# A change to a kernel

A Trainium2 kernel in raw Bass. Each change is traced through the code before it is run; then its result is given, and at the end why.

## The inputs

From the reference program:

~~~python
D_MODEL = 2048
BATCH = 1
SEQ = 256
DEPTH = 1
CTX_LEN = 256
GRID_W = 64
N_BRANCH = 4
BRANCH_W = D_MODEL // N_BRANCH
GROUP_W = 128
N_GROUPS = BRANCH_W // GROUP_W
N_IN_SLICES = 8
IN_W = N_IN_SLICES * BRANCH_W
POOL_WINDOWS = (2, 4, 8, 16)
CHUNK = 128
CONV_W = 4
LRU_C = 8.0
NA_HEADS = N_GROUPS
NA_HEAD_DIM = GROUP_W
NA_WIN_R = 8
NA_WIN_C = 16
D_FF = -(-(8 * D_MODEL) // (3 * 256)) * 256
EPS = 1e-6
NEG_INF = -1e30
kernel_name = "hybrid_pool_sgu_rglru_natten_gated_merge"
_drawn_inputs = setup_inputs
def setup_inputs(seed: int = 0) -> dict:
    key = jax.random.key(seed)
    ks = jax.random.split(key, 32)
    f32 = jnp.float32
    D = D_MODEL
    def nrm(k, shape, std):
        return jax.random.normal(k, shape, f32) * std
    a_c = jax.random.uniform(ks[21], (DEPTH, 2, BRANCH_W), f32, 0.9, 0.999)
    a_base = a_c ** (1.0 / LRU_C)
    return {
        "x": nrm(ks[0], (BATCH, SEQ, D), 1.0),
        "c": nrm(ks[1], (BATCH, D), 1.0),
        "ctx": nrm(ks[2], (BATCH, CTX_LEN, D), 1.0),
        "c_ctx": nrm(ks[3], (D,), 1.0),
        "w_mod": nrm(ks[4], (DEPTH, D, 6 * D), 0.5 * D ** -0.5),
        "b_mod": nrm(ks[5], (DEPTH, 6 * D), 0.02),
        "g_mix": 1.0 + nrm(ks[6], (DEPTH, D), 0.02),
        "g_ffn": 1.0 + nrm(ks[7], (DEPTH, D), 0.02),
        "g_final": 1.0 + nrm(ks[8], (D,), 0.02),
        "w_in": nrm(ks[9], (DEPTH, D, IN_W), D ** -0.5),
        "w_pool": nrm(ks[10], (DEPTH, N_GROUPS, GROUP_W, GROUP_W), GROUP_W ** -0.5),
        "pool_scale": 1.0 + nrm(ks[11], (DEPTH, BRANCH_W), 0.1),
        "gmlp_ln_g": 1.0 + nrm(ks[12], (DEPTH, BRANCH_W), 0.02),
        "w_sp": nrm(ks[13], (DEPTH, N_GROUPS, CHUNK, CHUNK), CHUNK ** -0.5),
        "b_sp": 1.0 + nrm(ks[14], (DEPTH, N_GROUPS, CHUNK), 0.1),
        "conv_w": nrm(ks[15], (DEPTH, CONV_W, BRANCH_W), CONV_W ** -0.5),
        "conv_b": nrm(ks[16], (DEPTH, BRANCH_W), 0.02),
        "w_rg": nrm(ks[17], (DEPTH, 2, N_GROUPS, GROUP_W, GROUP_W), GROUP_W ** -0.5),
        "b_rg": nrm(ks[18], (DEPTH, 2, BRANCH_W), 0.1),
        "w_ig": nrm(ks[19], (DEPTH, 2, N_GROUPS, GROUP_W, GROUP_W), GROUP_W ** -0.5),
        "b_ig": nrm(ks[20], (DEPTH, 2, BRANCH_W), 0.1),
        "lru_lam": jnp.log(a_base) - jnp.log1p(-a_base),
        "rpb": nrm(ks[22], (DEPTH, NA_HEADS, 2 * NA_WIN_R - 1, 2 * NA_WIN_C - 1), 0.1),
        "w_branch": nrm(ks[23], (DEPTH, N_BRANCH, BRANCH_W, D), BRANCH_W ** -0.5),
        "w_gate": nrm(ks[24], (DEPTH, D, N_BRANCH, D), D ** -0.5),
        "w_out": nrm(ks[25], (DEPTH, D, D), D ** -0.5),
        "w_ffn_gate": nrm(ks[26], (DEPTH, D, D_FF), D ** -0.5),
        "w_ffn_up": nrm(ks[27], (DEPTH, D, D_FF), D ** -0.5),
        "w_ffn_down": nrm(ks[28], (DEPTH, D_FF, D), D_FF ** -0.5),
    }
def setup_inputs(seed=0):
    import zlib
    import numpy as np
    out = dict(_drawn_inputs(seed))
    spreads = {}
    factors = {'g_mix': 5.79,
     'g_ffn': 33.597,
     'g_final': 23.021,
     'pool_scale': 14.576,
     'gmlp_ln_g': 67.16,
     'b_sp': 14.015,
     'b_rg': 23.971,
     'b_ig': 20.673,
     'rpb': 200.0,
     'conv_b': 10.387}
    for name, (base, spread) in spreads.items():
        noise = np.random.default_rng([zlib.crc32(name.encode()), seed]).standard_normal(out[name].shape)
        drawn = base * np.exp(spread * noise) if base else spread * noise
        out[name] = __import__('jax').numpy.asarray(drawn.astype(out[name].dtype))
    for name, factor in factors.items():
        out[name] = (out[name] * factor).astype(out[name].dtype)
    return out
~~~

## The kernel

This version passes the check below. Parts that the changes do not touch are left out, as marked.

~~~python
from contextlib import ExitStack
import numpy as np
import concourse.bass as bass
from concourse import mybir
F32 = mybir.dt.float32
F32R = mybir.dt.float32r
ALU = mybir.AluOpType
ACT = mybir.ActivationFunctionType
AX_X = mybir.AxisListType.X
P = 128
D = 2048
T = 256
KT = D // P
BW = 512
G4 = BW // P
# ... lines 16 to 20 left out
GRID = 64
WIN_R, WIN_C = 8, 16
POOL_WINDOWS = (2, 4, 8, 16)
PAD = 8
ZW = T + 2 * PAD
CONV = 4
LW = T + CONV
EPS = 1e-6
MASKED = -1e30
NDR = 7
PITCH = 128
START = [("mod", q, j) for q in range(2) for j in range(16)]
for _i in range(4):
    START += [("keys", _i // 2, _i % 2)] + [("mod", 2 + _i // 2, _i % 2 * 8 + j) for j in range(8)]
START += [("keys", q, j) for q in (2, 3) for j in range(2)]
STARTED = len(START)
START_RING = 6
WHOLE = {p for p, (kind, q, j) in enumerate(START) if kind == "mod" and q < 2 and j % 8 in (2, 4, 6)}
MOD_TURN = [26, START.index(("mod", 1, 15)) + 4, START.index(("mod", 2, 15)) + 4, STARTED - 4]
def after_turn(q, steps):
    return STARTED - 1 if q == 3 else MOD_TURN[q] + steps
WIN0 = STARTED - 8
MIX0 = WIN0 + 8 * 8
BLK = NB * 8 + NB * 2
OUT0 = MIX0 + 4 * BLK
FFN0 = OUT0 + 4 * 8
LOOP0 = FFN0 + 16
LAST0 = LOOP0 + (FC - 1) * 24
S_POOL, S_U, S_V, S_LRU, S_LG, S_Q, S_K, S_VAL = range(8)
WIN_ORDER = (S_K, S_VAL, S_Q, S_LRU, S_POOL, S_V, S_U, S_LG)
PA_BMOD, PA_GMIX, PA_GFFN = 0, 96, 112
# ... lines 52 to 62 stand in the diff
    def did(self, ins):
        ins.then_inc(self.sem, 1)
        self.n += 1
        return ins
    def wait(self, back=0):
        n = self.n - back
        self.eng.wait_ge(self.sem, n if self.i is None else n + self.i * self.per)
    def enter(self, i, first, per):
        self.i, self.per, self.n0 = i, per, self.n
        self.n -= first * per
    def leave(self, first, count):
        assert self.n + first * self.per - self.n0 == self.per, (self.n + first * self.per - self.n0, self.per)
        self.i = None
        self.n = self.n0 + count * self.per
def build(nc, x, c, ctx, c_ctx, w_mod, b_mod, g_mix, g_ffn, g_final, w_in, w_pool, pool_scale,
          gmlp_ln_g, w_sp, b_sp, conv_w, conv_b, w_rg, b_rg, w_ig, b_ig, lru_lam, rpb,
          w_branch, w_gate, w_out, w_ffn_gate, w_ffn_up, w_ffn_down, cst, rc, out):
    ctxs = ExitStack()
    with ctxs:
        def sb(name, shape, dt=F32):
            return ctxs.enter_context(nc.sbuf_tensor(name, shape, dt))
        def sem(name):
            return ctxs.enter_context(nc.semaphore(name))
        RAW = sb("RAW", [P, RING, PC])
        HI = sb("HI", [P, RING, PC], F32R)
        LO = sb("LO", [P, RING, PC], F32R)
        H = sb("H", [P, 2, KT, 2, T], F32R)
        HX = H[:, 1, :, :, :]
        Y = H[:, 0, :, :, :]
        HID = H[:, 0, 0:G4, :, :]
# ... lines 93 to 97 left out
        PB = sb("PB", [P, PB_N])
# ... lines 99 to 105 left out
        MR = sb("MR", [P, 2, BW])
        ACCM = sb("ACCM", [P, 2, BW])
        RSTD = ACCM[:, 0, 0:T]
        ATT = sb("ATT", [P, 8704])
# ... lines 110 to 113 left out
        KTT = ATT[:, 0:2048].rearrange("p (h t) -> p h t", h=G4)
        VAL = ATT[:, 2048:4096].rearrange("p (s n) -> p s n", s=4)
        QT = ATT[:, 4096:5120].rearrange("p (h t) -> p h t", h=G4)
        TB = ATT[:, 5120:6656].rearrange("p (h j n) -> p h j n", h=G4, j=6)
# ... lines 118 to 120 left out
        LT = ATT[:, 4096:8192].rearrange("p (u a e) -> p u a e", u=2, a=4)
# ... lines 122 to 125 left out
        BR = sb("BR", [P, 12896])
# ... lines 127 to 130 left out
        LP = BR[:, 0:2080].rearrange("p (g s w) -> p g s w", g=G4, s=2)
        LG = BR[:, 2080:3104]
        RC = BR[:, 2080:3104].rearrange("p (g t) -> p g t", g=G4)
        U = BR[:, 3104:4128].rearrange("p (g t) -> p g t", g=G4)
        V = BR[:, 4128:5152].rearrange("p (s n) -> p s n", s=2)
        ZP = BR[:, 5152:6240].rearrange("p (g w) -> p g w", g=G4)
        Z = BR[:, 6240:7264].rearrange("p (b e) -> p b e", b=2)
        YF = BR[:, 7264:8288].rearrange("p (g t) -> p g t", g=G4)
        PR = BR[:, 6240:8288].rearrange("p (u e) -> p u e", u=4)
        SW = BR[:, 8288:11360].rearrange("p (m n) -> p m n", m=24)
        WSPT = BR[:, 11360:11872].rearrange("p (g n) -> p g n", g=G4)
        LNG = BR[:, 11872:12384]
        BSP = BR[:, 12384:12896]
        HS = BR[:, 11360:11616]
# ... lines 145 to 161 left out
        toeplitz = nc.dram_tensor("toeplitz_rows", [NB * NDR * GRID * PITCH], F32, kind="Internal").ap()
# ... lines 163 to 169 left out
        def s(name):
            if name not in S:
                S[name] = sem(name)
            return S[name]
# ... lines 174 to 181 left out
        def _(sp):
# ... lines 183 to 197 left out
            tokens = (ctx[0, 0:P, :], ctx[0, P:T, :], x[0, 0:P, :], x[0, P:T, :])
            for p, (kind, q, j) in enumerate(START):
# ... lines 200 to 206 left out
            for n, sl in enumerate(WIN_ORDER):
# ... lines 208 to 259 left out
]
            for dst, r0, src in rows:
                n = src.shape[0]
                pool.dma_start(dst[r0:r0 + n, :], src).then_inc(s("rows_in"), 16)
# ... lines 264 to 271 left out
            for i, (m0, src) in enumerate(((0, w_pool[0]), (4, w_sp[0]), (8, w_rg[0].rearrange("a g p n -> (a g) p n")),
                                           (16, w_ig[0].rearrange("a g p n -> (a g) p n")))):
                n = src.shape[0]
                pool.dma_start(SW[:, m0:m0 + n, :], src.rearrange("m p n -> p m n")).then_inc(s("small_in"), 16)
            pool.dma_start(LNG, gmlp_ln_g.to_broadcast([P, BW])).then_inc(s("small_in"), 16)
            pool.dma_start(BSP, b_sp.rearrange("a g n -> a (g n)").to_broadcast([P, BW])).then_inc(s("small_in"), 16)
            pool.dma_start(RC.rearrange("p g t -> p (g t)"), rc.rearrange("(a n) -> a n", a=1).to_broadcast([P, 4 * T]))\
                .then_inc(s("small_in"), 16)
            pool.wait_ge(s("toeplitz_out"), 16)
            for half in range(2):
                for h in range(NB):
                    src = bass.AP(toeplitz.tensor, (h * NDR + 1 - half) * GRID * PITCH + GRID - 1,
                                  [[PITCH - 1, GRID], [GRID * PITCH, 6], [1, GRID]])
                    pool.dma_start(TB[half * GRID:(half + 1) * GRID, h, :, :], src).then_inc(s("tb_in"), 16)
# ... lines 286 to 302 left out
        def _(act):
# ... lines 304 to 317 left out
            def input_context(q):
# ... lines 319 to 322 left out
                for k in (2 * q, 2 * q + 1):
                    i = act.activation(XT[:, 0, k, :], XT[:, 0, k, :], ACT.Identity, scale=A1[:, k, 1:2], bias=MC1[:, k, 1:2])
# ... lines 325 to 329 left out
            def start(p):
# ... lines 331 to 335 left out
                if p == 13:
                    act.wait_ge(s("ssq"), 4)
                    act.activation(ST[:, 4:8], ST[:, 0:4], ACT.Sqrt, bias=EPSC[:, 0:1], scale=1.0 / D).then_inc(s("rms"), 1)
# ... lines 339 to 343 left out
                for q in range(4):
                    for part in range(2):
                        done = START.index(("mod", q, 8 * part + 7))
# ... lines 347 to 362 left out
            def evac_win(n):
# ... lines 364 to 371 left out
                elif sl == S_Q:
                    i = act.activation(flat(ATT[:, 4096:5120]), pair(0), ACT.Copy, scale=float(P) ** -0.5)
                elif sl == S_LRU:
                    for g in range(G4):
                        i = act.activation(LP[:, g, :, 2:2 + T], ps[:, 4 + g, :].rearrange("p (s t) -> p s t", s=2), ACT.Copy)
                elif sl == S_POOL:
                    for b in range(2):
                        i = act.activation(ZP[:, 2 * b:2 * b + 2, PAD:PAD + T],
# ... lines 380 to 384 left out
                else:
                    act.wait_ge(s("pooled"), 1)
                    i = act.activation(flat(LG), pair(2), ACT.Copy)
                i.then_inc(s("win_read"), 1)
# ... lines 389 to 397 left out
            def straight(w):
                if w % 8 == 3 and 8 < w < 68:
                    evac_win(w // 8 - 1)
                if w == 18:
# ... lines 402 to 404 left out
                    act.activation(LRC[:, 1, :], LRC[:, 0, :], ACT.Exp, scale=-1.0).then_inc(s("explam"), 1)
# ... lines 406 to 409 left out
                if w == 55:
                    act.wait_ge(s("v_stats"), 1)
                    act.activation(ST[:, 32:34], ST[:, 28:32].rearrange("p (t e) -> p t e", e=2)[:, :, 1], ACT.Sqrt,
                                   bias=EPSC[:, 0:1]).then_inc(s("v_std"), 1)
                for half, w0 in enumerate((ATT_A, ATT_B)):
                    if w == w0 + 4:
                        for u in range(4):
                            act.wait_ge(s("row_max"), 4 * half + u + 1)
                            act.activation(PR[:, u, :], ps[:, 4 + u, :], ACT.Exp, bias=ST[:, 8 + u:9 + u],
                                           accum_out=ST[:, 12 + u:13 + u]).then_inc(s("exps"), 1)
                    if w == w0 + 11:
                        for u in range(4):
                            act.wait_ge(s("p_turned"), 4 * half + u + 1)
                            if half:
                                act.wait_ge(s("att_av"), 2)
                            act.activation(PT[:, u // 2, :, u % 2 * P:u % 2 * P + P],
                                           ps[:, 4 + u, :].rearrange("p (j t) -> p j t", j=4), ACT.Copy).then_inc(s("pt"), 1)
                    if w == w0 + 16:
                        for hh in range(2):
                            act.wait_ge(s("att_av"), 2 * half + hh + 1)
                            act.wait_ge(s("h_last_read"), 1)
                            act.activation(Y[:, 12 + 2 * half + hh, 0, :], ps[:, 4 + 2 * hh, 0:T], ACT.Copy).then_inc(s("att_hi"), 1)
                if w == SMALL_MM + 4:
                    act.wait_ge(s("pool_mm"), 1)
                    for g in range(G4):
                        act.activation(Y[:, g, 0, :], ps[:, 4 + g // 2, g % 2 * T:g % 2 * T + T], ACT.Copy,
                                       scale=PB[:, PB_PS + g:PB_PS + g + 1]).then_inc(s("pool_hi"), 1)
                if w == SMALL_MM + 5:
                    act.wait_ge(s("sgu_float"), 1)
                    act.activation(Y[:, 4:8, 0, :], YF, ACT.Copy).then_inc(s("sgu_hi"), 1)
                if w == 70:
                    act.wait_ge(s("gelu_arg"), 1)
                    act.activation(S4[:, 3, :], S4[:, 3, :], ACT.Sigmoid, scale=2.0 * (2.0 / np.pi) ** 0.5).then_inc(s("gelu_sig"), 1)
                for g in range(G4):
                    if w == LRU_0 + LRU_STEP * g + 4:
                        for d in range(2):
                            n = 2 * g + d
                            act.wait_ge(s("lru_mm"), n + 1)
                            if g:
                                act.wait_ge(s("lru_scan"), 2 * g - 1 + d)
                            else:
                                act.wait_ge(s("att_out"), 4)
                            col = d * 4 + g
                            act.activation(LT[:, d, 0, :], ps[:, 4 + 2 * d, :], ACT.Sigmoid, bias=PB[:, PB_BR + col:PB_BR + col + 1]).then_inc(s("lru_r"), 1)
                            act.activation(LT[:, d, 1, :], ps[:, 5 + 2 * d, :], ACT.Sigmoid, bias=PB[:, PB_BI + col:PB_BI + col + 1]).then_inc(s("lru_i"), 1)
                    if w == LRU_0 + LRU_STEP * g + 5:
                        for d in range(2):
                            n = 2 * g + d
                            col = d * 4 + g
                            act.wait_ge(s("lru_r"), n + 1)
                            act.activation(LT[:, d, 2, :], LT[:, d, 0, :], ACT.Tanh, scale=LRC[:, 6, col:col + 1]).then_inc(s("lru_t"), 1)
                            act.activation(LT[:, d, 3, :], LT[:, d, 0, :], ACT.Exp, scale=LRC[:, 7, col:col + 1]).then_inc(s("lru_e"), 1)
# ... lines 462 to 468 stand in the diff
                if w in (75, 83, 91, 99):
                    gate(0, (w - 75) // 8, 2 * ((w - 75) // 8 % 2))
            for w in range(8, 104):
                high((WIN0 + w) // 4, w % 4)
                straight(w)
            with act.Fori(1, 4) as f:
                for w in range(BLK):
                    high(f * (BLK // 4) + (MIX0 + w) // 4, w % 4)
                    if w in (11, 19, 27, 35):
                        n = (w - 11) // 8
                        gate(f, n, 2 * (n % 2))
            def merged_high(f):
                act.wait_ge(s("merge_add"), 4 * f + 4)
                act.wait_ge(used, MIX0 + 3 * BLK + 32 + 4)
                act.activation(HX[:, 4 * f:4 * f + 4, 0, :], MG[:, f, :].rearrange("p (k t) -> p k t", k=4), ACT.Copy)\
                    .then_inc(s("mg_hi"), 1)
            for f in range(4):
                merged_high(f)
            for b in range(8):
                act.wait_ge(s("x_turned_again"), b + 1)
                act.activation(XM[:, b % 4 * 4:b % 4 * 4 + 4, b // 4 * P:b // 4 * P + P],
                               ps[:, 4 + b % 4, :].rearrange("p (k t) -> p k t", k=4), ACT.Copy).then_inc(s("xm_set"), 1)
            def square(n):
                act.wait_ge(s("xm_new"), n + 1)
                if n:
                    act.wait_ge(s("sq_used"), n)
                act.activation(SQ, XM[:, 4 * n:4 * n + 4, :], ACT.Square).then_inc(s("sq"), 1)
            for n in range(4):
# ... lines 497 to 503 left out
            act.activation(RSTD[:, :], ps[:, 6, 0:T], ACT.Sqrt, bias=EPSC[:, 0:1], scale=1.0 / D).then_inc(s("rms2"), 1)
            high(FFN0 // 4, 1)
            for q in range(8):
                b = MG[:, q // 2, q % 2 * 512:q % 2 * 512 + 512]
                act.wait_ge(s("h2_scaled"), q + 1)
                for t in range(2):
                    k = 2 * q + t
                    i = act.activation(b[:, t * T:t * T + T], b[:, t * T:t * T + T], ACT.Identity, bias=MC2[:, KT + k:KT + k + 1])
# ... lines 512 to 548 left out
            act.activation(ST[:, 10:12], ST[:, 8:10], ACT.Sqrt, bias=EPSC[:, 0:1], scale=1.0 / D).then_inc(s("rms3"), 1)
            act.wait_ge(s("rstd3"), 1)
            for half in range(2):
                cols = slice(half * D // 2, (half + 1) * D // 2)
                act.activation(OTOK[:, 0, cols], OTOK[:, 0, cols], ACT.Copy, scale=ST[:, 10:11]).then_inc(s("rows_done0"), 1)
        @block.vector
        def _(dve):
            own = Own(dve, own_v)
            tt, ts, stt = dve.tensor_tensor, dve.tensor_scalar, dve.scalar_tensor_tensor
            def first_low(p):
                dve.wait_ge(hi_done, p + 1)
                tt(LO[:, p % RING, :], raw_first(p), HI[:, p % RING, :], ALU.subtract).then_inc(lo_done, 2 if p + 1 in WHOLE else 1)
            def low(p, j):
                dve.wait_ge(hi_done, p + 1)
                tt(LO[:, j % RING, :], RAW[:, j % RING, :], HI[:, j % RING, :], ALU.subtract).then_inc(lo_done, 1)
# ... lines 564 to 573 left out
            tt(SCF[:, :, :], ps[:, 6, 0:2 * KT].rearrange("p (w k) -> p w k", w=2),
# ... lines 575 to 577 left out
            tt(SC[:, :, 2:4], SCF[:, :, :].rearrange("p w k -> p k w"), SC[:, :, 0:2], ALU.subtract).then_inc(s("sc_lo"), 1)
            def mod1_columns(q):
# ... lines 580 to 583 left out
                own.did(tt(mc, rows[:, :, :, 0:2], bias.unsqueeze(3).to_broadcast([P, 2, 4, 2]), ALU.add)); own.wait()
                own.did(tt(mc, rows[:, :, :, 2:4], mc, ALU.add)); own.wait()
                stt(A1[:, 4 * q:4 * q + 4, :], MC1[:, KT + 4 * q:KT + 4 * q + 4, :], 1.0,
                    PA[:, PA_GMIX + 4 * q:PA_GMIX + 4 * q + 4].unsqueeze(2).to_broadcast([P, 4, 2]), ALU.add, ALU.mult)\
                    .then_inc(s("mod1_ready"), 1)
                dve.wait_ge(s("mod1_ready"), q + 1)
            def input_float(q):
# ... lines 591 to 593 left out
                for k in (2 * q, 2 * q + 1):
                    i = ts(XT[:, 1, k, :], XT[:, 1, k, :], A1[:, k, 0:1], MC1[:, k, 0:1], ALU.mult, ALU.add)
                i.then_inc(s("h_float"), 1)
            def input_low(q):
                dve.wait_ge(s("h_hi"), q + 1)
                tt(H[:, :, 2 * q:2 * q + 2, 1, :], XT[:, :, 2 * q:2 * q + 2, :], H[:, :, 2 * q:2 * q + 2, 0, :],
                   ALU.subtract).then_inc(s("h_lo"), 1)
            def start(p):
# ... lines 602 to 611 left out
                if 14 <= p < 18:
                    k = p - 14
                    ts(XTOK[:, k, :], XTOK[:, k, :], ST[:, 4 + k:5 + k], None, ALU.mult).then_inc(s("rows_scaled"), 1)
# ... lines 615 to 634 left out
            own.did(dve.memset(LP[:, :, :, 2 + T:LW], 0.0))
            own.did(dve.memset(ZP[:, :, 0:PAD], 0.0))
            own.did(dve.memset(ZP[:, :, PAD + T:ZW], 0.0))
            def split_low(hi_sem, n, lo, src, hi_ap, done):
                dve.wait_ge(s(hi_sem), n)
                tt(lo, src, hi_ap, ALU.subtract).then_inc(s(done), 1)
            def mod_tile(g, k, acc):
                if isinstance(g, int) and g < EARLY:
                    src = MR[:, k % 2, :]
                    dve.wait_ge(s(f"mod_landed{k % 2}"), g * (KT // 2 * 16) + 16 * (k // 2 + 1))
                else:
                    src = MR4[:, k % 4, :]
                    dve.wait_ge(s(f"mod4_landed{k % 4}"), g * (KT // 4 * 16) + 16 * (k // 4 + 1 - EARLY * KT // 4))
                if k:
                    dve.wait_ge(s("mod_used"), g * KT + (k + 2))
                    i = stt(acc, src, SCF[:, 0, k:k + 1], acc, ALU.mult, ALU.add)
                else:
                    i = ts(acc, src, SCF[:, 0, k:k + 1], None, ALU.mult)
                i.then_inc(s("mod_used"), 1)
            def mod_columns(g, bank):
                dve.wait_ge(s("mod_turned"), g + 1)
                sums = MC2[:, bass.ds(g * 4, 4)]
                own.did(dve.reduce_sum(sums, ps[:, bank, :].rearrange("p (k n) -> p k n", k=4), AX_X))
                own.wait()
                tt(sums, sums, PA[:, bass.ds(g * 4 + 32, 4)], ALU.add).then_inc(s("mod_read"), 1)
            def straight(w):
                if MOD2_0 <= w < MOD2_0 + EARLY * KT:
                    mod_tile((w - MOD2_0) // 16, (w - MOD2_0) % 16, ACCM[:, (w - MOD2_0) // 16 % 2, :])
                if w in (47, 63):
                    mod_columns((w - 47) // 16, 0)
                if w == 20:
                    dve.wait_ge(s("explam"), 1)
                    own.did(ts(LRC[:, 2, :], LRC[:, 1, :], 2.0, None, ALU.add)); own.wait()
                    own.did(dve.reciprocal(LRC[:, 2, :], LRC[:, 2, :])); own.wait()
                    own.did(tt(LRC[:, 2, :], LRC[:, 2, :], LRC[:, 1, :], ALU.mult)); own.wait()
                    own.did(tt(LRC[:, 3, :], LRC[:, 2, :], LRC[:, 2, :], ALU.mult)); own.wait()
                    own.did(ts(LRC[:, 4, :], LRC[:, 3, :], 1.0 / 17, 1.0 / 15, ALU.mult, ALU.add)); own.wait()
                    for d in (13, 11, 9, 7, 5, 3, 1):
                        own.did(tt(LRC[:, 4, :], LRC[:, 4, :], LRC[:, 3, :], ALU.mult)); own.wait()
                        own.did(ts(LRC[:, 4, :], LRC[:, 4, :], 1.0 / d, None, ALU.add)); own.wait()
                    own.did(stt(LRC[:, 4, :], LRC[:, 4, :], 2.0, LRC[:, 2, :], ALU.mult, ALU.mult)); own.wait()
                    own.did(ts(LRC[:, 5, :], PB[:, PB_LAM:PB_LAM + 8], -1.0, 0.0, ALU.mult, ALU.max)); own.wait()
# ... lines 677 to 683 stand in the diff
                for half, w0 in enumerate((ATT_A, ATT_B)):
                    if w == w0 + 4:
                        for u in range(4):
                            dve.wait_ge(s("scores"), 4 * half + u + 1)
                            dve.reduce_max(ST[:, 8 + u:9 + u], ps[:, 4 + u, :], AX_X, negate=True).then_inc(s("row_max"), 1)
                    if w == w0 + 6:
                        for u in range(4):
                            dve.wait_ge(s("exps"), 4 * half + u + 1)
                            own.did(dve.reciprocal(ST[:, 12 + u:13 + u], ST[:, 12 + u:13 + u]))
                        own.wait()
                        for u in range(4):
                            ts(PR[:, u, :], PR[:, u, :], ST[:, 12 + u:13 + u], None, ALU.mult).then_inc(s("probs"), 1)
                    if w == w0 + 17:
                        for hh in range(2):
                            split_low("att_hi", 2 * half + hh + 1, Y[:, 12 + 2 * half + hh, 1, :], ps[:, 4 + 2 * hh, 0:T],
                                      Y[:, 12 + 2 * half + hh, 0, :], "att_out")
                if w == 54:
                    dve.wait_ge(s("win_read"), 6)
                    for t in range(2):
                        own.did(dve.bn_stats(ST[:, 16 + 6 * t:22 + 6 * t], V[:, t, :]))
                    own.wait()
                    for t in range(2):
                        own.did(dve.bn_aggr(ST[:, 28 + 2 * t:30 + 2 * t], ST[:, 16 + 6 * t:22 + 6 * t]))
                    own.wait()
                    dve.memset(ST[:, 53:54], 0.0).then_inc(s("v_stats"), 1)
                if w == 56:
                    dve.wait_ge(s("v_std"), 1)
                    own.did(dve.reciprocal(ST[:, 32:34], ST[:, 32:34])); own.wait()
                    for t in range(2):
                        own.did(ts(V[:, t, :], V[:, t, :], ST[:, 28 + 2 * t:29 + 2 * t], ST[:, 32 + t:33 + t], ALU.subtract, ALU.mult))
                    own.wait()
# ... lines 715 to 741 stand in the diff
                    g3 = S4[:, 3, :]
                    own.did(tt(g3, LG, LG, ALU.mult)); own.wait()
                    own.did(ts(g3, g3, 0.044715, 1.0, ALU.mult, ALU.add)); own.wait()
                    tt(g3, g3, LG, ALU.mult).then_inc(s("gelu_arg"), 1)
                if w == 72:
                    dve.wait_ge(s("gelu_sig"), 1)
                    tt(LG, LG, S4[:, 3, :], ALU.mult).then_inc(s("gelu_made"), 1)
                    dve.wait_ge(s("gelu_made"), 1)
                if w == SMALL_MM + 5:
                    dve.wait_ge(s("pool_mm"), 1)
                    for g in range(G4):
                        if g == 0:
                            dve.wait_ge(s("pool_hi"), 4)
                        stt(Y[:, g, 1, :], ps[:, 4 + g // 2, g % 2 * T:g % 2 * T + T], PB[:, PB_PS + g:PB_PS + g + 1],
                            Y[:, g, 0, :], ALU.mult, ALU.subtract).then_inc(s("pool_lo"), 1)
                if w == SMALL_MM + 4:
                    dve.wait_ge(s("pool_mm"), 1)
                    dve.wait_ge(s("sgu_mm"), 1)
                    for t in range(2):
                        own.did(tt(YF[:, :, t * P:t * P + P], ps[:, 6 + t, :].rearrange("p (g t) -> p g t", g=4),
                                   BSP.rearrange("p (g t) -> p g t", g=4), ALU.add))
                    own.wait()
                    tt(YF, YF, U, ALU.mult).then_inc(s("sgu_float"), 1)
                if w == SMALL_MM + 6:
                    split_low("sgu_hi", 1, Y[:, 4:8, 1, :], YF, Y[:, 4:8, 0, :], "sgu_lo")
                for g in range(G4):
                    if w == LRU_0 + LRU_STEP * g + 6:
                        z = Z[:, g % 2, :]
                        for d in range(2):
                            n = 2 * g + d
                            R, I, TH, EA = (LT[:, d, k, :] for k in range(4))
# ... lines 773 to 800 stand in the diff
                if w in [LRU_0 - 3 + LRU_STEP * g for g in range(G4)]:
                    g = (w - (LRU_0 - 3)) // LRU_STEP
                    z = Z[:, g % 2, :].rearrange("p (s t) -> p s t", s=2)
                    dve.wait_ge(s("win_read"), 4)
                    if g == 0:
                        dve.wait_ge(s("pooled"), 1)
                    if g >= 2:
                        dve.wait_ge(s("lru_w"), 2 * (g - 1))
                    own.did(ts(z, LP[:, g, :, 0:T], PB[:, PB_CW + g:PB_CW + g + 1], PB[:, PB_CB + g:PB_CB + g + 1], ALU.mult, ALU.add))
                    for k in range(1, CONV):
                        own.wait()
                        i = stt(z, LP[:, g, :, k:k + T], PB[:, PB_CW + 4 * k + g:PB_CW + 4 * k + g + 1], z, ALU.mult, ALU.add)
                        if k < CONV - 1:
                            own.did(i)
                        else:
                            i.then_inc(s("conv"), 1)
            def merge(f, n, b):
                dve.wait_ge(used, f * BLK + (MIX0 + 34 + 2 * n + 4))
                dve.wait_ge(s("gate_read"), f * 4 + (n + 1))
                m = flat(MG[:, f, :]) if isinstance(f, int) else MG[:, bass.ds(f, 1), :].rearrange("p o (b e) -> p (o b) e", b=2)
                if n == 0:
                    tt(m, pair(b), flat(S4[:, n, :]), ALU.mult).then_inc(s("merge_read"), 1)
                    dve.wait_ge(s("merge_read"), f * 4 + (n + 1))
                    dve.memset(ST[:, 54:55], 0.0).then_inc(s("merge_add"), 1)
                else:
                    tt(flat(S4[:, n, :]), pair(b), flat(S4[:, n, :]), ALU.mult).then_inc(s("merge_read"), 1)
                    dve.wait_ge(s("merge_read"), f * 4 + (n + 1))
                    dve.wait_ge(s("merge_add"), f * 4 + n)
                    tt(m, m, flat(S4[:, n, :]), ALU.add).then_inc(s("merge_add"), 1)
            for w in range(8, 104):
                low(WIN0 + w, w % 4)
# ... lines 832 to 838 left out
            with dve.Fori(1, 4) as f:
                own.enter(f, 1, 3)
                for w in range(BLK):
# ... lines 842 to 844 left out
                    if w in (6, 21, 34):
                        mod_columns(f * 3 + (6, 21, 34).index(w) - 1, 4)
# ... lines 847 to 864 left out
            def a2():
                dve.wait_ge(s("mod_read"), 12)
                stt(A2[:, :], MC2[:, 2 * KT:3 * KT], 1.0, PA[:, PA_GFFN:PA_GFFN + KT], ALU.add, ALU.mult).then_inc(s("a2"), 1)
            def residual(n):
# ... lines 869 to 871 left out
                for k in range(4):
                    o = pair(2 * (n % 2))[:, k // 2, k % 2 * T:k % 2 * T + T]
                    i = stt(XM[:, 4 * n + k, :], o, MC2[:, 4 * n + k:4 * n + k + 1], XM[:, 4 * n + k, :], ALU.mult, ALU.add)
# ... lines 875 to 895 left out
            for q in range(8):
                for t in range(2):
                    k = 2 * q + t
                    i = stt(MG[:, q // 2, (q % 2 * 2 + t) * T:(q % 2 * 2 + t + 1) * T], XM[:, k, :], A2[:, k:k + 1], RSTD[:, :],
# ... lines 900 to 905 left out
            def ffn_gated(m, last):
                dve.wait_ge(s("ffn_sig"), m + 1)
                tt(flat(TG), pair(0), flat(SG), ALU.mult).then_inc(s("ffn_gate_read"), 1)
            def hidden(m, last):
                dve.wait_ge(used, last + 1 + 4)
                dve.wait_ge(s("ffn_gate_read"), m + 1)
                tt(flat(HD), pair(2), flat(TG), ALU.mult).then_inc(s("hid_float"), 1)
            def hidden_low(m):
                dve.wait_ge(s("hid_hi"), m + 1)
                tt(HID[:, :, 1, :], HD.rearrange("p (k t) -> p k t", k=4), HID[:, :, 0, :], ALU.subtract).then_inc(s("hid_lo"), 1)
            def down(m, n, last):
                dve.wait_ge(used, last + 1 + 4)
                dve.wait_ge(s("down_read"), m * 4 + (n + 1))
                tt(flat(ACC[:, n, :]), pair(4 + 2 * (n % 2)), flat(ACC[:, n, :]), ALU.add).then_inc(s("down_read"), 1)
# ... lines 920 to 943 left out
            def final_add(n):
                for k in range(4):
                    kk = 4 * n + k
                    i = own.did(stt(XM[:, kk, :], ACC[:, n, k * T:k * T + T], g2[:, kk:kk + 1], XM[:, kk, :], ALU.mult, ALU.add))
            def final_down(n):
                dve.wait_ge(used, LAST0 + 2 * n + 2 + 4)
                for k in range(4):
                    kk = 4 * n + k
                    i = stt(XM[:, kk, :], ps[:, 4 + 2 * (n % 2) + k // 2, k % 2 * T:k % 2 * T + T], g2[:, kk:kk + 1], XM[:, kk, :],
                            ALU.mult, ALU.add)
                i.then_inc(s("xf_new"), 1)
            def final_rows(n):
                for t in range(2):
                    i = 2 * n + t
                    dve.wait_ge(s("sqf"), i + 1)
                    tt(OTOK[:, t, n * BW:(n + 1) * BW], ps[:, i % 4, :], GFB[:, n * BW:(n + 1) * BW], ALU.mult).then_inc(s("y_read"), 1)
            for w in range(8):
                low(LAST0 + w, w)
                if w == 3:
# ... lines 963 to 967 left out
                    own.did(tt(g2, g2, PA[:, 80:96], ALU.add))
# ... lines 969 to 995 left out
            for half in range(2):
                cols = slice(half * D // 2, (half + 1) * D // 2)
                ts(OTOK[:, 1, cols], OTOK[:, 1, cols], ST[:, 11:12], None, ALU.mult).then_inc(s("rows_done1"), 1)
        @block.tensor
        def _(pe):
            mm = pe.matmul
            def turn(o, src, start=True):
                n = src.shape[0]
                return mm(o, src, IDENT[0:n, 0:n], start=start, stop=True, is_transpose=True, skip_group_check=True)
# ... lines 1005 to 1021 left out
            def piece_rows(p, j, lhs, outs, k0, first, last):
                ready(p)
                for t in range(2):
                    wh, wl = HI[:, j % RING, t * BW:(t + 1) * BW], LO[:, j % RING, t * BW:(t + 1) * BW]
                    for q, o in enumerate(outs):
# ... lines 1027 to 1031 left out
            def halves(b):
                return lambda f: (ps[:, b + f // 2, f % 2 * T:f % 2 * T + T], f % 2 == 0)
# ... lines 1034 to 1047 left out
            def start(p):
# ... lines 1049 to 1065 left out
                if p in MOD_TURN:
                    q = MOD_TURN.index(p)
# ... lines 1068 to 1074 left out
            for p, (kind, q, j) in enumerate(START):
# ... lines 1076 to 1089 left out
                else:
                    ready(p)
                    for t in range(2):
                        for w, part in enumerate((HI, LO)):
# ... lines 1094 to 1102 left out
            def straight(w):
                if w in (44, 60):
                    g = (w - 44) // 16
                    pe.wait_ge(s("win_read"), (5, 7)[g])
# ... lines 1107 to 1109 left out
                if w == 18:
                    pe.wait_ge(s("small_in"), 16 * 7)
                    for g in range(G4):
                        i = turn(ps[:, 2, g * P:g * P + P], SW[:, 4 + g, :], start=g == 0)
                    i.then_inc(s("wsp_turned"), 1)
                for half, w0 in enumerate((ATT_A, ATT_B)):
                    if w == w0:
                        pe.wait_ge(s("win_read"), 4)
# ... lines 1118 to 1121 left out
                        for u in range(4):
# ... lines 1123 to 1125 left out
                            mm(o[:, T:2 * T], IDENT, TB[:, h, 2 - 2 * t:6 - 2 * t, :], start=False, stop=True,
                               skip_group_check=True).then_inc(s("scores"), 1)
                    if w == w0 + 7:
                        for u in range(4):
                            pe.wait_ge(s("probs"), 4 * half + u + 1)
                            for j in range(4):
                                i = turn(ps[:, 4 + u, j * P:j * P + P], PR[:, u, j * P:j * P + P], start=j == 0)
                            i.then_inc(s("p_turned"), 1)
                    if w == w0 + 12:
                        for hh in range(2):
                            h = 2 * half + hh
                            pe.wait_ge(s("pt"), 4 * half + 2 * hh + 2)
                            for j in range(4):
                                i = mm(ps[:, 4 + 2 * hh, 0:T], VAL[:, j, h * P:h * P + P], PT[:, hh, j, :], start=j == 0,
                                       stop=j == 3, skip_group_check=True)
                            i.then_inc(s("att_av"), 1)
                if w == SMALL_MM:
                    pe.wait_ge(s("att_out"), 4)
                    pe.wait_ge(s("pooled"), 1)
                    for g in range(G4):
                        i = mm(ps[:, 4 + g // 2, g % 2 * T:g % 2 * T + T], SW[:, g, :], YF[:, g, :], start=g % 2 == 0,
                               stop=True, skip_group_check=True)
                    i.then_inc(s("pool_mm"), 1)
                    pe.wait_ge(s("vn"), 2)
                    pe.wait_ge(s("wspt"), 1)
                    for t in range(2):
                        for g in range(G4):
                            i = mm(ps[:, 6 + t, g * P:g * P + P], V[:, t, g * P:g * P + P], WSPT[:, g, :], start=g == 0,
                                   stop=True, skip_group_check=True)
                    i.then_inc(s("sgu_mm"), 1)
                for g in range(G4):
                    if w == LRU_0 + LRU_STEP * g:
                        pe.wait_ge(s("conv"), g + 1)
                        pe.wait_ge(s("pool_lo"), 4)
                        pe.wait_ge(s("sgu_float"), 1)
                        if g:
                            pe.wait_ge(s("lru_i"), 2 * g)
                        for d in range(2):
                            mm(ps[:, 4 + 2 * d, :], SW[:, 8 + 4 * d + g, :], Z[:, g % 2, :], start=True, stop=True)
                            mm(ps[:, 5 + 2 * d, :], SW[:, 16 + 4 * d + g, :], Z[:, g % 2, :], start=True, stop=True)\
                                .then_inc(s("lru_mm"), 1)
            win_wait = {2: 1, 3: 2, 4: 3, 5: 1, 6: 5, 7: 6}
            for n, sl in enumerate(WIN_ORDER):
                if n == 0:
                    continue
                if n == 1:
                    pe.wait_ge(s("mrow"), 8)
                if n in win_wait:
                    pe.wait_ge(s("win_read"), win_wait[n])
                if n == 5:
                    pe.wait_ge(s("wspt"), 1)
                for j in range(8):
                    p = WIN0 + 8 * n + j
                    k0, first, last = 2 * j, j == 0, j == 7
                    if sl == S_LRU:
                        piece(p, j, both, banks(4), k0, first, last)
                    elif sl == S_VAL:
                        piece_rows(p, j, turned_tokens, [ps[:, 4 + q, :] for q in range(4)], k0, first, last)
                    elif sl == S_V:
                        piece_rows(p, j, lambda k, q: turned_tokens(k, 2 + q), [ps[:, 2 + q, :] for q in range(2)], k0, first, last)
                    else:
# ... lines 1187 to 1198 left out
            for n in range(NB):
                if n < 2:
                    pe.wait_ge(s("win_read"), 7 + n)
# ... lines 1202 to 1214 left out
            with pe.Fori(1, 4) as f:
                base = MIX0 + f * BLK
                for n in range(NB):
# ... lines 1218 to 1221 left out
                    for w in gate_group(base, n):
                        if w in (2, 17, 30):
                            i = (2, 17, 30).index(w) - 1
# ... lines 1225 to 1241 left out
            def sum_squares(n, name, count, first, last):
                pe.wait_ge(s(name), count)
                for k in range(4):
                    i = mm(ps[:, 6, 0:T], ONES[:, :], SQ[:, k * T:k * T + T], start=first and k == 0, stop=last and k == 3,
# ... lines 1246 to 1312 left out
def shape_constants():
# ... lines 1314 to 1319 left out
    t = np.arange(T)
    rc = [1.0 / (np.clip(t + w // 2, 0, T) - np.clip(t - w // 2, 0, T)) for w in POOL_WINDOWS]
    return cst, np.concatenate(rc).astype(np.float32)
def kernel(**inputs):
# ... lines 1324 to 1332 left out
    args.append(nc.dram_tensor("out_0", (1, T, D), F32, kind="ExternalOutput").ap())
# ... lines 1334 to 1336 left out
~~~

## The check

Each version is built for the chip and then run in the instruction-level simulator with its race detector on. The run must end, and the outputs must be finite and agree with the reference within bounds. A version can fail by a data race, a semaphore race, a deadlock, NaN or inf, wrong values, a read of memory that it has not written, or a refusal by the build. The simulator fills memory that was never written with NaN and refuses most reads of bytes that still belong to an earlier tile.

## Change 1, to the kernel above

~~~diff
--- before.py
+++ after.py
@@ -52,11 +52,11 @@
 PB_PS, PB_CW, PB_CB, PB_BR, PB_BI, PB_LAM = 0, 4, 20, 24, 32, 40
 PB_N = 48
 CST_MASK, CST_N = 128, 192
-ATT_A, ATT_B = 32, 49
-SMALL_MM = 67
+ATT_A, ATT_B = 29, 46
+SMALL_MM = 64
 MOD2_0, EARLY, MOD_TILES = 24, 3, 3 * KT
 MOD_AT = [[t for t in range(MOD_TILES) if 2 + t * (BLK - 2) // MOD_TILES == w] for w in range(BLK)]
-LRU_0, LRU_STEP = 72, 5
+LRU_0, LRU_STEP = 69, 6
 class Own:
     def __init__(self, eng, sem):
         self.eng, self.sem, self.n, self.i, self.per = eng, sem, 0, None, 0
@@ -462,7 +462,7 @@
                     if w == LRU_0 + LRU_STEP * g + 7:
                         for d in range(2):
                             act.wait_ge(s("lru_w"), 2 * g + d + 1)
-                            act.activation(LT[:, d, 3, :], LT[:, d, 3, :], ACT.Sqrt, scale=4.0).then_inc(s("lru_s"), 1)
+                            act.activation(LT[:, d, 2, :], LT[:, d, 2, :], ACT.Sqrt).then_inc(s("lru_s"), 1)
                     if w == LRU_0 + LRU_STEP * g + 9:
                         act.wait_ge(s("lru_float"), g + 1)
                         act.activation(Y[:, 8 + g, 0, :], HS, ACT.Copy).then_inc(s("lru_hi"), 1)
@@ -677,7 +677,7 @@
                     own.did(tt(LRC[:, 5, :], LRC[:, 5, :], LRC[:, 4, :], ALU.add)); own.wait()
                     own.did(ts(LRC[:, 6, :], LRC[:, 5, :], 4.0, None, ALU.mult))
                     own.did(ts(LRC[:, 7, :], LRC[:, 5, :], -8.0, None, ALU.mult))
-                if w == 30:
+                if w == 26:
                     dve.wait_ge(s("tb_in"), 16 * 8)
                     tt(TB.rearrange("p h j n -> p (h j) n"), TB.rearrange("p h j n -> p (h j) n"),
                        CST[:, CST_MASK:CST_MASK + GRID].unsqueeze(1).to_broadcast([P, 24, GRID]), ALU.add).then_inc(s("tb"), 1)
@@ -715,27 +715,21 @@
                     dve.wait_ge(s("small_in"), 16 * 7)
                     for t in range(2):
                         tt(V[:, t, :], V[:, t, :], LNG, ALU.mult).then_inc(s("vn"), 1)
-                if w == 58:
-                    dve.wait_ge(s("win_read"), 5)
-                    dve.wait_ge(s("small_in"), 16 * 7)
-                    dve.wait_ge(s("p_turned"), 8)
-                    A, B = Z[:, 0, :], Z[:, 1, :]
-                    for g, win in enumerate(POOL_WINDOWS):
-                        src, o, lo_, hi_ = ZP[:, g, :], 1, 1, ZW
-                        dst = A
-                        own.did(tt(dst[:, 1:ZW], ZP[:, g, 0:ZW - 1], ZP[:, g, 1:ZW], ALU.add))
-                        own.wait()
-                        a, b = 1, ZW
-                        step = 1
-                        cur = dst
-                        while 2 * step < win:
-                            nxt = B if cur is A else A
-                            own.did(tt(nxt[:, a + step:b - step], cur[:, a:b - 2 * step], cur[:, a + 2 * step:b], ALU.add))
-                            own.wait()
-                            a, b, step, cur = a + step, b - step, 2 * step, nxt
-                        own.did(tt(YF[:, g, :], cur[:, PAD:PAD + T], RC[:, g, :], ALU.mult))
-                        own.wait()
-                    tt(YF, YF, ZP[:, :, PAD:PAD + T], ALU.subtract).then_inc(s("pooled"), 1)
+                if 57 <= w < 57 + G4:
+                    g, win = w - 57, POOL_WINDOWS[w - 57]
+                    if g == 0:
+                        dve.wait_ge(s("win_read"), 5)
+                        dve.wait_ge(s("small_in"), 16 * 7)
+                        dve.wait_ge(s("p_turned"), 8)
+                    cur, nxt = Z[:, 0, :], Z[:, 1, :]
+                    own.did(tt(cur[:, 1:ZW], ZP[:, g, 0:ZW - 1], ZP[:, g, 1:ZW], ALU.add)); own.wait()
+                    a, b, step = 1, ZW, 1
+                    while 2 * step < win:
+                        own.did(tt(nxt[:, a + step:b - step], cur[:, a:b - 2 * step], cur[:, a + 2 * step:b], ALU.add)); own.wait()
+                        a, b, step, cur, nxt = a + step, b - step, 2 * step, nxt, cur
+                    own.did(tt(YF[:, g, :], cur[:, PAD:PAD + T], RC[:, g, :], ALU.mult)); own.wait()
+                    if g == G4 - 1:
+                        tt(YF, YF, ZP[:, :, PAD:PAD + T], ALU.subtract).then_inc(s("pooled"), 1)
                 if w == 69:
                     dve.wait_ge(s("win_read"), 8)
                     dve.wait_ge(s("att_av"), 4)
@@ -773,28 +767,26 @@
                             dve.wait_ge(s("lru_i"), n + 1)
                             own.did(tt(I, I, z, ALU.mult))
                             dve.wait_ge(s("lru_e"), n + 1)
-                            own.did(ts(EA, EA, 1.0, 0.5, ALU.add, ALU.mult)); own.wait()
-                            own.did(tt(TH, TH, EA, ALU.mult)); own.wait()
-                            own.did(ts(R, TH, -2.0, 1.0, ALU.mult, ALU.add))
-                            tt(EA, TH, EA, ALU.mult).then_inc(s("lru_w"), 1)
+                            own.did(stt(TH, EA, 1.0, TH, ALU.add, ALU.mult)); own.wait()
+                            stt(TH, EA, 1.0, TH, ALU.add, ALU.mult).then_inc(s("lru_w"), 1)
                     if w == LRU_0 + LRU_STEP * g + 8:
                         for d in range(2):
                             n = 2 * g + d
                             R, I, TH, EA = (LT[:, d, k, :] for k in range(4))
                             dve.wait_ge(s("lru_s"), n + 1)
-                            own.did(tt(I, EA, I, ALU.mult)); own.wait()
+                            own.did(tt(I, TH, I, ALU.mult)); own.wait()
                             if d == 0:
-                                dve.tensor_tensor_scan(TH, R, I, 0.0, ALU.mult, ALU.add).then_inc(s("lru_scan"), 1)
+                                dve.tensor_tensor_scan(R, EA, I, 0.0, ALU.mult, ALU.add).then_inc(s("lru_scan"), 1)
                             else:
-                                own.did(dve.tensor_tensor_scan(TH[:, 0:T][:, ::-1], R[:, 0:T][:, ::-1], I[:, 0:T][:, ::-1],
+                                own.did(dve.tensor_tensor_scan(R[:, 0:T][:, ::-1], EA[:, 0:T][:, ::-1], I[:, 0:T][:, ::-1],
                                                                0.0, ALU.mult, ALU.add))
                                 own.wait()
-                                dve.tensor_tensor_scan(TH[:, T:2 * T][:, ::-1], R[:, T:2 * T][:, ::-1], I[:, T:2 * T][:, ::-1],
-                                                       TH[:, 0:1], ALU.mult, ALU.add).then_inc(s("lru_scan"), 1)
+                                dve.tensor_tensor_scan(R[:, T:2 * T][:, ::-1], EA[:, T:2 * T][:, ::-1], I[:, T:2 * T][:, ::-1],
+                                                       R[:, 0:1], ALU.mult, ALU.add).then_inc(s("lru_scan"), 1)
                         dve.wait_ge(s("lru_scan"), 2 * g + 2)
                         if g:
                             dve.wait_ge(s("lru_lo"), g)
-                        own.did(tt(HS, LT[:, 0, 2, T:2 * T], LT[:, 1, 2, T:2 * T], ALU.add)); own.wait()
+                        own.did(tt(HS, LT[:, 0, 0, T:2 * T], LT[:, 1, 0, T:2 * T], ALU.add)); own.wait()
                         tt(HS, HS, LG[:, g * T:g * T + T], ALU.mult).then_inc(s("lru_float"), 1)
                     if w == LRU_0 + LRU_STEP * g + 10:
                         split_low("lru_hi", g + 1, Y[:, 8 + g, 1, :], HS, Y[:, 8 + g, 0, :], "lru_lo")
~~~

### Trace

1. Hunks in order.
 - Constants: `ATT_A, ATT_B` go from 32, 49 to 29, 46; `SMALL_MM` from 67 to 64; `LRU_0, LRU_STEP` from 72, 5 to 69, 6. They move steps on PE, ACT and DVE (PSUM banks 4 to 7; ATT, PR, PT, YF, LT, Z).
 - ACT, `LRU_0 + LRU_STEP * g + 7`: the Sqrt moves from LT slot 3 with scale 4 to slot 2; semaphores `lru_w`, `lru_s`.
 - DVE: the TB mask add moves from w 30 to w 26; `tb_in`, `tb`.
 - DVE pooling: one block at w 58 becomes four, w 57 to 60; ZP, Z, YF, RC; `win_read`, `small_in`, `p_turned`, `pooled`.
 - DVE gate arithmetic: two `stt` replace four operations; the scans take EA and write R (slot 0); HS reads slot 0.

2. LRU arithmetic. With `TH` = tanh(y) and `EA` = a = exp(-2y) (`LRC` 6 and 7 are 4 and -8 times one column, which fits), the old code made TH(1+a)/2 = (1-a)/2, R = 1-2·that = a, and (1-a)(1+a)/4 under a Sqrt with scale 4. The new code makes (a+1)·tanh = 1-a, then (a+1)(1-a) = 1-a², then Sqrt. Both give sqrt(1-a²), and a is `EA` itself. `own.wait()` stands between the two `stt`, and the second increments `lru_w`, for which ACT waits. The values agree. Both `stt` run on DVE over three fp32 tiles, with 1.0 as an immediate.

3. Slot 0 reuse. HS now reads `LT[:, 0, 0, T:2 * T]`, while ACT's next sigmoid writes `LT[:, d, 0, :]` after only `lru_scan` `2 * g - 1 + d`. Can the g=1 sigmoid overtake the g=0 HS read? That sigmoid is at w = 69+6+4 = 79. ACT's g=0 step +9 is at w = 78 and executes `act.wait_ge(s("lru_float"), g + 1)`; `lru_float` is incremented by the second HS operation, which follows the first through `own.wait()`. ACT passes 78 before 79, so the read is ordered. The same holds for g=2 (84 before 85) and g=3 (90 before 91).

4. Conv steps are w = 66, 72, 78, 84. For g=2 the wait `lru_w` >= 2 is met at DVE step 75, before 78; for g=3, `lru_w` >= 4 at step 81, before 84. PE's LRU matmuls are at 69, 75, 81, 87, each after its conv. The last DVE step, 87+10 = 97, lies inside `range(8, 104)`. No trouble here.

5. Pooling. At w=57 (g=0, window 2) the while loop does not run and `YF[:, 0, :]` is written. At w=58 (window 4) one extra addition goes from Z[:, 0] to Z[:, 1]. At w=60 (window 16) there are three, the result ending in Z[:, 1]. Each operation is followed by `own.wait()`, and the subtract at w=60 increments `pooled` once. PR covers Z and YF, and `p_turned` >= 8 is taken at g=0 before the first write. PE's second transposes are at 46+7 = 53. ACT's wait for `pooled` in `evac_win(7)` falls at w=67, after 60. Conv at w=66 also follows. The count stays 1, so these waits are served.

6. SMALL_MM. PE at 64 waits for `att_out` >= 4; the last of those comes from DVE at 46+17 = 63, and `att_hi` from ACT at 62. Pool evacuations are at 68 on ACT and 69 on DVE. The order follows the old one, moved by three.

7. The moved attention steps need their producers; the diff moved the TB add but not the evacuations. PE at `w == w0` runs `pe.wait_ge(s("win_read"), 4)`. `win_read` rises once per `evac_win`, through `i.then_inc(s("win_read"), 1)`. ACT calls it under `if w % 8 == 3 and 8 < w < 68: evac_win(w // 8 - 1)`. Trips by hand: w=11 gives n=0 (S_K) and value 1; w=19 gives n=1 (S_VAL) and 2; w=27 gives n=2 (S_Q) and 3; w=35 gives n=3 (S_LRU) and 4. So the fourth increment belongs to ACT step 35. Does ACT reach step 35 without needing the attention?

8. ACT's first attention step is `w == w0 + 4`, formerly 32+4 = 36, one past 35. Now it is 29+4 = 33. There, for u=0, ACT runs `act.wait_ge(s("row_max"), 4 * half + u + 1)`, that is `row_max` >= 1. ACT walks `for w in range(8, 104)` calling `straight(w)`, so step 33 is issued before 35. The Trainium skill (PSUM page) states that the ScalarE queue is strict FIFO, and a wait ahead in ACT's stream holds what stands behind it.

9. Who raises `row_max` to 1? DVE at w=33: `dve.wait_ge(s("scores"), 4 * half + u + 1)`, then `reduce_max(...)`. `scores` is incremented by PE's `mm(o[:, T:2 * T], IDENT, TB..., ...)` in the `w == w0` block, after the `win_read` >= 4 wait. The cycle is:
 - ACT 33 needs `row_max` 1 from DVE 33;
 - DVE 33 needs `scores` 1 from PE 29;
 - PE 29 needs `win_read` 4 from ACT 35, which stands behind ACT 33.
 When ACT stands at 33, `win_read` is 3. No run order breaks this.

10. Could the fourth increment come from elsewhere? The printed consumers agree with one increment per evacuation in `WIN_ORDER`: PE's `win_wait` asks 3 for n=4, DVE's `bn_stats` asks 6 for S_V, and `w == 69` asks 8 for S_LG. An unlisted extra increment would break those counts. Lines 389 to 397 are left out, but nothing printed points to one.

11. A second view of the same fault. S_LRU is n=3, with pieces at w 24 to 31 into `banks(4)`, read back as `ps[:, 4 + g, :]`, banks 4 to 7. The scores are written in the same banks, so the wait for `win_read` 4 is needed. If the left-out call is PE `straight(8 * n + j)`, PE would stop at 29 with pieces 30 and 31 of that very product unissued. The exact call is left out, but steps 8 and 9 do not depend on it, because the ACT order alone closes the cycle.

12. The second half: PE 46, ACT 50 and DVE 50 all come after `win_read` 4 would be met. The early TB add at 26 waits for `tb_in` 128 from the pool queue, which shares nothing with this cycle. Neither alters the finding.

13. Weighing: the new arithmetic, slot reuse and pooling close. The attention shift by three puts ACT's wait for `row_max` two steps ahead of the evacuation that permits the scores; this is met around step 33 on every schedule, before any output and before the LRU code. The forecast is a deadlock between ACT, DVE and PE.

Verdict before the run: it deadlocks (chance of passing: 3 in 100).

### Result

The version deadlocked.

~~~text
DeadlockException: Deadlock detected!
simulate(): machine quiescent with 18 timeline(s) still parked — deadlock:
  Core 0: DVE waits for PE, PE waits for ACT, ACT waits for DVE.
  The program has branches, so an instruction said to be still to come may never run.
  Core 0: DVE is stuck at I-3093 (TensorReduce, kernel.py:688): scores (Sem219) is 0 and must be >= 1. PE I-6075 (Matmu
~~~

## Trying a fix

Steps 7 to 9 found this cycle: the cut message's `scores` (Sem219) at 0, needed as 1, is DVE I-3093's wait, held by `ATT_A` 29. Restoring `ATT_A, ATT_B` to 32, 49 puts ACT's first wait behind its fourth `win_read` and keeps the halves' spacing.

~~~diff
--- before.py
+++ after.py
@@ -53,5 +53,5 @@
 PB_N = 48
 CST_MASK, CST_N = 128, 192
-ATT_A, ATT_B = 29, 46
+ATT_A, ATT_B = 32, 49
 SMALL_MM = 64
 MOD2_0, EARLY, MOD_TILES = 24, 3, 3 * KT
~~~

ACT evacuates S_LRU at 35 and waits for `row_max` at 36, so the cycle is open. The new risk is `SMALL_MM` 64: PE then waits for `att_out` 4 from DVE 66, which needs ACT 65 and PE 61. With four pieces likely in flight, both can get there. PE's second transposes at 56 stand before the pooling wait at 57. The early TB add at 26 and the LRU spacing stay unproved, but their printed waits close. Chance of passing: 82 in 100.

The patched version passed the check.

The run confirms that the cycle is gone and that no later printed step deadlocks or races in the simulator; the patched version was not run on a chip. It cures the fault and gives up the attention half of the shift. `SMALL_MM` 64 stays, so PE there waits for `att_out` from DVE 66; 67 would restore that order. The ring depth in the forecast was a guess at left-out lines, and no run tested the other hunks alone.

## Why change 1 failed

The deciding rule is from the code: a wait may not precede, in its own stream, the increment that its own release depends on. Before the change, `ATT_A` 32 put ACT's first `row_max` wait at 36, one step behind the evacuation of S_LRU at 35. The Trainium skill's page on debugging hangs names an unsatisfiable set of semaphore waits as a cause of kernel hangs, so a chip would hang too (not run).

The trace in hindsight. The verdict before the run was right, and steps 7 to 9 decided it; recounted, these hold. Step 2 says three fp32 tiles in passing, but each `stt` touches two, `TH` and `EA`. Step 10 inferred from the printed counts that no further increment stands in the left-out lines, and step 11 rested on a conditional reading of the left-out PE call; the deadlock fits both but shows neither directly. The deadlocked run never reached the LRU algebra, the slot reuse and the split pooling of steps 2 to 5. The patched version carries them unchanged and passed, which fits those steps. Step 6 holds for the failing version's constants; in the patched version the last `att_out` comes at DVE 66, after PE's step 64.

To carry over. When step constants in a hand-interleaved kernel move, recompute for each engine where the unmoved producers stand, and check that no wait now precedes in its stream an increment which its own release depends on.
